# A change to a kernel

A Trainium2 kernel in raw Bass. Each change is traced through the code before it is run; then its result is given, and at the end why.

## The inputs

From the reference program:

~~~python
D_MODEL = 1024
BATCH = 1
SEQ = 512
DEPTH = 2
GRID_W = 64
CTX_LEN = 256
F32 = jnp.float32
EPS = 1e-6
NEG = -1e30
N_MOD = 9
FFN_RESIDUAL = 0.5
D_FF = 256 * math.ceil(8 * D_MODEL / 3 / 256)
HEAD_DIM = 64
A_Q_HEADS = D_MODEL // (2 * HEAD_DIM)
A_KV_HEADS = max(1, A_Q_HEADS // 4)
WINDOW = 128
BLOCK = 128
ROPE_BASE = 10000.0
R_DIM = 64
R_HEADS = D_MODEL // (2 * R_DIM)
R_CHUNK = 128
R_MIN_EXP = 5.0
A_Q_W = A_Q_HEADS * HEAD_DIM
A_KV_W = A_KV_HEADS * HEAD_DIM
R_W = R_HEADS * R_DIM
Q_WIDTHS = (A_Q_W, R_W, R_W)
KV_WIDTHS = (A_KV_W, A_KV_W, R_W, R_W)
Q_SIDE = sum(Q_WIDTHS)
IN_W = Q_SIDE + sum(KV_WIDTHS)
MIX_W = A_Q_W + R_W
HY_EMB = 33
HY_ORDER = 64
HY_SHORT = 3
HY_MAX_DECAY = math.log(1e-2) / 0.3
HY_MIN_DECAY = math.log(1e-2) / 1.5
N_EVEN = (DEPTH + 1) // 2
N_ODD = DEPTH // 2
kernel_name = 'hybrid_swa_retention_hyena_prefix_dit'
_drawn_inputs = setup_inputs
def setup_inputs(seed: int = 0) -> dict:
    key = jax.random.key(seed)
    ks = iter(jax.random.split(key, 32))
    D = D_MODEL
    def nrm(shape, s):
        return jax.random.normal(next(ks), shape, F32) * s
    expo = jnp.arange(R_HEADS, dtype=F32) + R_MIN_EXP
    decay0 = jnp.log(2.0 ** expo - 1.0)
    return {
        'x': nrm((BATCH, SEQ, D), 1.0),
        'c': nrm((BATCH, D), 1.0),
        'ctx': nrm((BATCH, CTX_LEN, D), 1.0),
        'c_ctx': nrm((D,), 1.0),
        'w_mod': nrm((DEPTH, D, N_MOD * D), 0.5 * D ** -0.5),
        'b_mod': nrm((DEPTH, N_MOD * D), 0.02),
        'norm_pre': 1.0 + nrm((DEPTH, 3, D), 0.02),
        'norm_post': 1.0 + nrm((DEPTH, 3, D), 0.02),
        'ffn_gate': nrm((DEPTH, 2, D, D_FF), D ** -0.5),
        'ffn_up': nrm((DEPTH, 2, D, D_FF), D ** -0.5),
        'ffn_down': nrm((DEPTH, 2, D_FF, D), D_FF ** -0.5),
        'mix_w_in': nrm((N_EVEN, D, IN_W), D ** -0.5),
        'attn_sink': nrm((N_EVEN, A_Q_HEADS), 0.5),
        'ret_decay': decay0 + nrm((N_EVEN, 2, R_HEADS), 0.1),
        'mix_w_out': nrm((N_EVEN, MIX_W, D), MIX_W ** -0.5),
        'hy_w_in': nrm((N_ODD, D, 3 * D), D ** -0.5),
        'hy_b_in': nrm((N_ODD, 3 * D), 0.02),
        'hy_short_w': nrm((N_ODD, HY_SHORT, 3 * D), HY_SHORT ** -0.5),
        'hy_short_b': nrm((N_ODD, 3 * D), 0.02),
        'hy_f0': nrm((N_ODD, HY_EMB, HY_ORDER), HY_EMB ** -0.5),
        'hy_fb0': nrm((N_ODD, HY_ORDER), 0.1),
        'hy_f1': nrm((N_ODD, HY_ORDER, HY_ORDER), HY_ORDER ** -0.5),
        'hy_fb1': nrm((N_ODD, HY_ORDER), 0.1),
        'hy_f2': nrm((N_ODD, HY_ORDER, HY_ORDER), HY_ORDER ** -0.5),
        'hy_fb2': nrm((N_ODD, HY_ORDER), 0.1),
        'hy_f3': nrm((N_ODD, HY_ORDER, 2 * D), 0.05 * HY_ORDER ** -0.5),
        'hy_freq': 1.0 + nrm((N_ODD, HY_ORDER), 0.02),
        'hy_bias': nrm((N_ODD, D), 1.0),
        'hy_w_out': nrm((N_ODD, D, D), D ** -0.5),
    }
def setup_inputs(seed=0):
    import zlib
    import numpy as np
    out = dict(_drawn_inputs(seed))
    spreads = {}
    factors = {'norm_pre': 3.172,
     'norm_post': 5.307,
     'attn_sink': 64.0,
     'hy_b_in': 6.024,
     'hy_short_b': 5.597,
     'hy_fb0': 4.56,
     'hy_fb1': 4.791,
     'hy_fb2': 2.941,
     'hy_freq': 8.0}
    for name, (base, spread) in spreads.items():
        noise = np.random.default_rng([zlib.crc32(name.encode()), seed]).standard_normal(out[name].shape)
        drawn = base * np.exp(spread * noise) if base else spread * noise
        out[name] = jnp.asarray(drawn.astype(out[name].dtype))
    for name, factor in factors.items():
        out[name] = (out[name] * factor).astype(out[name].dtype)
    return out
~~~

## The kernel

This version passes the check below. Parts that the changes do not touch are left out, as marked.

~~~python
from contextlib import ExitStack
import math
import numpy as np
import concourse.bass as bass
from concourse import mybir
F32 = mybir.dt.float32
F32R = mybir.dt.float32r
ALU = mybir.AluOpType
ACT = mybir.ActivationFunctionType
AX = mybir.AxisListType
P = 128
D = 1024
KT = D // P
SEQ = 512
CTX = 256
ALL = SEQ + CTX
D_FF = 2816
FT = D_FF // P
HALF_TILES = (12, 10)
HEAD = 64
# ... lines 21 to 24 left out
RING = 4
BANKS = 4
IN_TILES = 22
MASK_W = 3 * P
HB = 256
POS_TILES = 8
HID = 64
# ... lines 32 to 41 left out
WITH_CTX = AK + AV + RV + RK
ROTATED = [t for t in FIRST if t in AK + AQ + RQ]
FIRST_CTX = FIRST.index(AK[0])
FIRST_SPLITS = [()] + [(n + 3,) for n in range(1, len(FIRST) - 1)] + [()]
# ... lines 46 to 51 stand in the diff
        slots += [(rows, [a], SEQ), (ctx, [a, b], CTX), (rows, [b], SEQ)]
    return slots + [("gate", [t], SEQ) for t in RG[1:]]
SLOTS = make_slots()
LAST_SLOT = {t: s for s, (_, ts, _) in enumerate(SLOTS) for t in ts}
# ... lines 56 to 58 left out
ROT_SLOTS = [s for s, (kind, _, _) in enumerate(SLOTS) if kind == "rot"]
VAL_SLOTS = [s for s, (kind, _, _) in enumerate(SLOTS) if kind in ("val", "val_ctx")]
# ... lines 61 to 91 left out
def stepped(eng, n, body, unrolled=False):
# ... lines 93 to 101 left out
    def __init__(self, src, blocks, cols, mods=None):
        self.src, self.blocks, self.cols, self.mods = src, blocks, cols, mods
        self.first = 0
        self.unrolled = False
# ... lines 106 to 108 left out
    def __init__(self, first, layer, v, steps, who=0, other=None, after=0):
        self.first, self.layer, self.v, self.steps, self.who, self.other = first, layer, v, steps, who, other or {}
        self.after = after
# ... lines 112 to 116 left out
def build(nc, io):
    stages = []
    def stage(name, src, blocks, cols, mods=None):
        s = Stage(src, blocks, cols, mods)
        s.first = stages[-1][1].first + stages[-1][1].blocks if stages else 0
        stages.append((name, s))
        return s
    ffns = []
    for which, half0, half1 in [(0, Mods(2, 0, 2, 6), Mods(8, 0, 1, 4, 1, {0: (8, 0)})), (0, None, None)]:
# ... lines 126 to 129 left out
    for s in (ffns[0][2], ffns[0][3], ffns[1][0], ffns[1][3]):
        s.unrolled = True
    mix_in = stage("mix_in", io["mix_in"], IN_TILES, 1024)
    mix_out = stage("mix_out", io["mix_out"], KT, 1024)
    for which, half0, half1 in [(1, None, Mods(12, 1, 0, 4)), (2, Mods(16, 1, 4, 5, after=1), None)]:
        ffns.append([stage("gu", io["gate_up"][which, 0:24], 24, 1024, half0),
                     stage("dn", io["down_a"][which], 16, 768),
                     stage("gu", io["gate_up"][which, 24:44], 20, 1024, half1),
                     stage("dn", io["down_b"][which], 16, 640)])
# ... lines 139 to 149 stand in the diff
    def cols_of(b):
        return next(s.cols for _, s in stages if s.first <= b < s.first + s.blocks)
    with ExitStack() as ctx:
        def sb(name, shape, dt=F32):
            return ctx.enter_context(nc.sbuf_tensor(name, shape, dt))
        def sem(name):
            return ctx.enter_context(nc.semaphore(name))
        with ExitStack() as r:
            taper = r.enter_context(nc.sbuf_tensor("taper", [P, 4, 2, 512], F32))
            pos = r.enter_context(nc.sbuf_tensor("pos", [P, 512], F32))
# ... lines 160 to 165 left out
        with ExitStack() as r:
            h_hi = r.enter_context(nc.sbuf_tensor("h_hi", [P, KT, SEQ], F32R))
# ... lines 168 to 172 left out
        with ExitStack() as r:
            w_hi = r.enter_context(nc.sbuf_tensor("w_hi", [P, RING, 1024], F32R))
        spare_hi = sb("spare_hi", [P, RING, 1024])
        with ExitStack() as r:
            w_lo = r.enter_context(nc.sbuf_tensor("w_lo", [P, RING, 1024], F32R))
# ... lines 178 to 181 left out
        gain_out = sb("gain_out", [P, 2, 3, 2, KT])
# ... lines 183 to 187 left out
        ident = sb("ident", [P, P])
        ones = sb("ones", [P, P])
        eps = sb("eps", [P, 1])
        prod = sb("prod", [P, 2, SEQ])
        square = sb("square", [P, 2, SEQ])
        sumsq = sb("sumsq", [P, SEQ])
        rms = sb("rms", [P, 4])
# ... lines 195 to 198 left out
        warm = sb("warm", [P, 1])
        fb = sb("fb", [P, 4])
        sink = sb("sink", [P, HEADS])
        ret = sb("ret", [P, 2 * HEADS])
        log_decay = sb("log_decay", [P, 2 * HEADS])
        ls = sb("ls", [P, 6, 2 * HEADS])
# ... lines 205 to 210 stand in the diff
            def __enter__(self):
                scopes.append(ExitStack())
            def __exit__(self, *_):
                scopes.pop().close()
        def rb(name, shape, dt=F32):
            return scopes[-1].enter_context(nc.sbuf_tensor(name, shape, dt))
        with region():
            cx = rb("cx", [P, KT, CTX])
# ... lines 219 to 221 left out
            act_hi = rb("act_hi", [P, 12, SEQ], F32R)
            act_lo = rb("act_lo", [P, 12, SEQ], F32R)
            silu = square
            mod_raw = rb("mod_raw", [P, RING, 1024])
            c_row = rb("c_row", [P, D])
# ... lines 227 to 232 stand in the diff
            aq = rb("aq", [P, 4, SEQ])
            rq = rb("rq", [P, 4, SEQ])
            av = rb("av", [P, ALL // P, P])
# ... lines 236 to 289 left out
        psum = ctx.enter_context(nc.psum_tensor("psum", [P, 8, 512], F32))
        DOWN_BANK, STAT, RBC, MODP, MODT = (4, 3), 4, 5, 6, 7
        SUM_W = 64
        def sums_in(bank, tiles, col=0):
# ... lines 294 to 297 left out
        hi_split, lo_split, block_done, result_read = map(sem, ("hi_split", "lo_split", "block_done", "result_read"))
        silu_ready, act_hi_ready, act_ready = map(sem, ("silu_ready", "act_hi_ready", "act_ready"))
# ... lines 300 to 306 left out
        square_ready, square_used = sem("square_ready"), sem("square_used")
        stat_ready, rms_ready, rinv_ready, wide_ready, rbc_ready = map(
            sem, ("stat_ready", "rms_ready", "rinv_ready", "wide_ready", "rbc_ready"))
        norm_ready, full_ready, h_hi_ready, h_ready, x_ready = map(
            sem, ("norm_ready", "full_ready", "h_hi_ready", "h_ready", "x_ready"))
        stored = sem("stored")
# ... lines 313 to 332 left out
        def wait_slot(eng, s):
            if s in PARTIAL:
                eng.wait_ge(part_done, PARTIAL.index(s) + 1)
            else:
                eng.wait_ge(block_done, RING + mix_in.first + ORDER.index(SLOTS[s][1][-1]) + 1)
        side_loaded, padded, dve_step = sem("side_loaded"), sem("padded"), sem("dve_step")
# ... lines 339 to 341 left out
        scores_ready, scores_read, exp_ready, probs_ready = map(sem, ("scores_ready", "scores_read", "exp_ready", "probs_ready"))
        probs_turned, probs_t_ready, pv_done = map(sem, ("probs_turned", "probs_t_ready", "pv_done"))
# ... lines 344 to 352 left out
        hid_landed, hid_sum, hid_arg, hid_ready = map(sem, ("hid_landed", "hid_sum", "hid_arg", "hid_ready"))
        hid_step = [sem("hid_step0"), sem("hid_step1")]
        f3_landed, dft_landed, taps_sum, taps_ready = map(sem, ("f3_landed", "dft_landed", "taps_sum", "taps_ready"))
        taper_landed = [sem(f"taper_landed{i}") for i in range(4)]
        part_sum, odd_ready, filt_ready = map(sem, ("part_sum", "odd_ready", "filt_ready"))
        bias_landed, bias_in = sem("bias_landed"), sem("bias_in")
        odd_part = spare_hi[:, 2:4, :].rearrange("p b (a c) -> p (b a) c", c=512)
        filt_stored = [sem(f"filt_stored{d}") for d in range(3)]
        z_ready, mid_ready, conv_done, u_t_ready = map(sem, ("z_ready", "mid_ready", "conv_done", "u_t_ready"))
        u_turned, u_ready, filt_loaded = sem("u_turned"), sem("u_ready"), [[sem(f"filt_loaded{c}{d}") for d in range(3)] for c in range(2)]
        waves_loaded = sem("waves_loaded")
# ... lines 364 to 369 stand in the diff
        def _(sp):
            sp.dma_start(pos[:], io["pos"]).then_inc(hid_landed, 16)
            sp.dma_start(hid_w[:], io["hy_f"]).then_inc(hid_landed, 16)
            sp.dma_start(fb[:], io["hy_fb"]).then_inc(hid_landed, 16)
            sp.dma_start(c_cols[:], io["c_cols"]).then_inc(c_loaded, 16)
            sp.dma_start(f3[:], io["hy_f3"]).then_inc(f3_landed, 16)
            sp.dma_start(bias_row[0:1, :], io["hy_bias"]).then_inc(bias_landed, 16)
            for q in range(PAIRS):
                if q >= 4:
                    sp.wait_ge(taps_ready, (2, 7, 8, 6)[q - 4])
                sp.dma_start(taper[:, q % 4], io["decay"][q]).then_inc(taper_landed[q % 4], 16)
                if q == 3:
                    sp.dma_start(dft_f[:], io["dft_f"]).then_inc(dft_landed, 16)
                    sp.dma_start(x[:], io["x"]).then_inc(x_loaded, 16)
            sp.dma_start(c_row[:], io["c_rows"][0]).then_inc(c_row_loaded, 16)
            def load_block(b, rel, first, src):
                slot = (first + rel) % RING
                sp.wait_ge(lo_split, b + 1)
                sp.dma_start(raw[:, slot, 0:src.shape[-1]], src).then_inc(raw_landed[slot], 16)
            def store_filter(some):
                for n in some:
                    c, d = divmod(n, 3)
                    sp.wait_ge(filt_ready, 2 * n + 2)
                    sp.dma_start(filt_dram[c][:, d], made[:, d]).then_inc(filt_stored[d], 16)
            def run_stage(s):
                first = s.first
                def step(i, last):
                    for j in range(4):
                        load_block(first + 4 * i + j, j, first, s.src[4 * i + j])
                if s.blocks % 4 == 0:
                    stepped(sp, s.blocks // 4, step)
                else:
                    for b in range(s.blocks):
                        load_block(first + b, b, first, s.src[b])
# ... lines 404 to 415 left out
            first_stage(ffns[0][0])
            for s in ffns[0][1:] + ffns[1]:
                run_stage(s)
            run_stage(mix_in)
            run_stage(mix_out)
            for ss in ffns[2:4]:
                for s in ss:
# ... lines 423 to 434 stand in the diff
            pe.sem_inc(block_done, RING)
            pe.sem_inc(mod_used, RING)
            def three(out, w, cols, hi, lo, start, stop):
                slot, c = w
                pe.matmul(out, w_hi[:, slot, c:c + P], hi, start=start, stop=False)
                pe.matmul(out, w_hi[:, slot, c:c + P], lo, start=False, stop=False)
                return pe.matmul(out, w_lo[:, slot, c:c + P], hi, start=False, stop=stop)
# ... lines 442 to 454 left out
            def hidden(layer):
                for half in range(2):
# ... lines 457 to 460 left out
                    cols = slice(HB * half, HB * half + HB)
                    pe.matmul(psum[:, half, 0:HB], hid_w[:, layer, :], hid[:, cols] if layer else pos[:, cols],
                              start=True, stop=True).then_inc(hid_sum, 1)
            def make_taps(pairs):
                pe.wait_ge(f3_landed, 16)
                pe.wait_ge(hid_ready, 6)
                for q in pairs:
# ... lines 468 to 472 left out
                    for half in range(2):
                        rows = slice(HID * half, HID * half + HID)
# ... lines 475 to 497 left out
            def quad_hi(b0, p0, h0):
                pe.wait_ge(h_hi_ready, h0 - KT + 1)
                for j in range(4):
                    out, slot = psum[:, (p0 + j) % 4, :], (b0 + j) % RING
                    pe.matmul(out, w_hi[:, slot, 0:P], h_hi[:, 0, :], start=True, stop=False)
                    pe.matmul(out, w_lo[:, slot, 0:P], h_hi[:, 0, :], start=False, stop=False)
            def gate_up(s, T, beside=lambda i: None, paired_done=lambda: None):
                b0, p0 = s.first, at["p"]
                h0 = at["h"]
                together = 4 if s.quad else 2
                def step(i, last):
                    paired = isinstance(i, int) and i == 0
                    if paired:
                        for j in range(together):
                            pe.wait_ge(lo_split, RING + b0 + j + 1)
                            pe.wait_ge(result_read, p0 + j + 1)
                        if together == 4:
                            quad_hi(b0, p0, h0)
                        for k, j in side_by_side(together):
                            if j == 0:
                                pe.wait_ge(h_ready, h0 - KT + k + 1)
                            if together == 4 and k == 0:
                                pe.matmul(psum[:, (p0 + j) % 4, 0:T], w_hi[:, (b0 + j) % RING, 0:P], h_lo[:, 0, 0:T],
                                          start=False, stop=False)
                                continue
                            ins = three(psum[:, (p0 + j) % 4, 0:T], ((b0 + j) % RING, k * P), P, h_hi[:, k, 0:T], h_lo[:, k, 0:T],
                                        k == 0, k == KT - 1)
                            if k == KT - 1:
                                ins.then_inc(block_done, 1)
                        paired_done()
                    for j in range(together if paired else 0, 4):
                        pe.wait_ge(lo_split, RING + b0 + 4 * i + j + 1)
                        pe.wait_ge(result_read, p0 + 4 * i + j + 1)
                        bank = (p0 + j) % 4
                        slot = (b0 + j) % RING
                        for k in range(KT):
                            ins = three(psum[:, bank, 0:T], (slot, k * P), P, h_hi[:, k, 0:T], h_lo[:, k, 0:T],
                                        k == 0, k == KT - 1)
                        ins.then_inc(block_done, 1)
                        if j == 2:
                            beside(i)
                stepped(pe, s.blocks // 4, step, s.unrolled)
                at["p"] += s.blocks
                at["f"] += s.blocks // 2
            def down(s, T, tiles, beside=lambda i: None, bank_of_sums=None):
# ... lines 543 to 545 left out
                def step(i, last):
                    for dd in range(2):
                        bank = DOWN_BANK[dd]
                        if dd or not isinstance(i, int) or i:
                            pe.wait_ge(result_read, BANKS + p0 + 2 * i + dd - 1)
                        for half in range(2):
                            j = 2 * dd + half
                            slot = (b0 + j) % RING
# ... lines 554 to 611 left out
            def norm_sums(T, own, bank=STAT):
# ... lines 613 to 621 left out
                for d in range(added, KT):
                    pe.wait_ge(square_ready, KT * n + d + 1)
                    stat(square[:, d % 2, :], T, d == 0, d == KT - 1, bank).then_inc(square_used, 1)
            def norm_spread(T, bank=RBC, wide=rinv_wide):
                pe.wait_ge(wide_ready, at["norm"] + 1)
# ... lines 627 to 630 left out
            def norm(T, own):
                norm_sums(T, own)
                norm_spread(T)
            def ffn(ss, T):
                at["h"] += KT
                gate_up(ss[0], T)
                down(ss[1], T, HALF_TILES[0])
                gate_up(ss[2], T)
                down(ss[3], T, HALF_TILES[1])
                if ss[3].following:
                    fused_norm(ss[3])
# ... lines 642 to 647 stand in the diff
                def ctx_norm(i):
                    if not isinstance(i, int):
                        return
# ... lines 651 to 654 left out
                gate_up(sx[0], SEQ, ctx_norm, lambda: pe.wait_ge(filt_ready, PARTS))
                down(sx[1], SEQ, HALF_TILES[0])
# ... lines 657 to 823 left out
                def rows(t):
                    if t == 0:
                        pe.wait_ge(roped, ALL_ROT)
                        pe.wait_ge(v_ready, ALL_VAL)
                        pe.wait_ge(part_copied, len(COPY_SLOTS))
                    else:
                        pe.wait_ge(rows_copied, t)
                    for j in range(KEY_TILES):
                        ins = pe.transpose(psum[:, BANK_ROWS + j // 4, j % 4 * P:j % 4 * P + P], rk[:, t, j * P:j * P + P], ident[:, :])
                    ins.then_inc(rows_ready, 1)
# ... lines 834 to 963 left out
            def hyena():
# ... lines 965 to 1017 left out
                for n in range(4, 24):
                    b = hy_in.first + n
                    pe.wait_ge(lo_split, RING + b + 1)
                    pe.wait_ge(result_read, at["p"] + 1)
# ... lines 1022 to 1024 left out
                    ins.then_inc(block_done, 1)
# ... lines 1026 to 1035 left out
                for d in range(2):
                    pe.wait_ge(lo_split, RING + hy_out.first + d + 1)
                for k in range(KT):
                    pe.wait_ge(g_split, k + 1)
                    for d in range(2):
                        ins = three(psum[:, out_bank(d, p + d), :], ((hy_out.first + d) % RING, k * P), P, h_hi[:, k, :], h_lo[:, k, :],
                                    k == 0, k == KT - 1)
                        if k == KT - 1:
                            ins.then_inc(block_done, 1)
                at["p"] += 2
# ... lines 1046 to 1052 stand in the diff
            def split_hi(b0, i, cols):
                slot = b0 % RING
                act.wait_ge(raw_landed[slot], 16 * (i + b0 // RING + 1))
                act.wait_ge(block_done, b0 + 4 * i + 1)
                act.activation(w_hi[:, slot, 0:cols], raw[:, slot, 0:cols], ACT.Copy).then_inc(hi_split, 1)
            def ahead(s, i, rel, last):
                if last and s.first + 4 * i + rel >= total_blocks:
                    return
                cols = cols_of(s.first + 4 * i + rel) if last else s.cols
                split_hi(s.first + rel, i, cols)
            def hidden(layer):
                for half in range(2):
                    cols = slice(HB * half, HB * half + HB)
                    act.wait_ge(hid_arg, 2 * layer + half + 1)
                    act.activation(hid[:, cols], hid_arg_t[:, cols], ACT.Sin).then_inc(hid_ready, 1)
            def copy_odd(n):
# ... lines 1069 to 1071 left out
                act.activation(odd_part[:, n % 4, :], psum[:, 2 * (n % 2) + 1, :], ACT.Copy).then_inc(odd_ready, 1)
            def gate_up(s, T, beside=lambda i, j: None):
                b0, p0, f0 = s.first, at["p"], at["f"]
                def step(i, last):
                    for j in range(2):
                        if s.quad and isinstance(i, int) and i == 0:
                            ahead(s, i, 4 + j, last)
                        elif not (s is ffns[0][0] and isinstance(i, int) and (i, j) == (0, 0)):
                            ahead(s, i, 2 * j + 2, last)
                            ahead(s, i, 2 * j + 3, last)
                        bank = (p0 + 2 * j) % 4
                        act.wait_ge(block_done, RING + b0 + 4 * i + 2 * j + 1)
                        act.activation(silu[:, j, 0:T], psum[:, bank, 0:T], ACT.Silu).then_inc(silu_ready, 1)
                        act.wait_ge(result_read, BANKS + p0 + 4 * i + 2 * j + 2)
                        act.activation(act_hi[:, bass.ds(2 * i + j, 1), 0:T], prod[:, j:j + 1, 0:T],
                                       ACT.Copy).then_inc(act_hi_ready, 1)
                        beside(i, j)
                stepped(act, s.blocks // 4, step, s.unrolled)
                at["p"] += s.blocks
                at["f"] += s.blocks // 2
            def warm_root():
                act.activation(warm[:, :], eps[:, :], ACT.Sqrt)
            def gained(s, d, gain):
# ... lines 1095 to 1100 left out
                act.activation(slots[d % 2] if d else sum3, y[:, d, :], ACT.Square,
                               scale=gain[:, d:d + 1]).then_inc(gained_ready, 1)
# ... lines 1103 to 1111 left out
            def down(s, T, final, beside=lambda i, j: None, gain=None, far=False):
                n0, p0 = KT * at["norm"], at["p"]
# ... lines 1114 to 1155 left out
            def adaln_in(T, layer, i, who, hi, beside=lambda d: None):
                for d in range(KT):
                    beside(d)
                    adaln_tile(T, layer, i, who, hi, d)
                at["pre"] += 1
# ... lines 1161 to 1203 left out
            def ffn(ss, T, layer, i, who):
                adaln_in(T, layer, i, who, h_hi)
                act.activation(warm[:, :], eps[:, :], ACT.Silu)
                gate_up(ss[0], T)
                def row_again(i, dd):
                    if ss is ffns[2] and isinstance(i, int) and (i, dd) == (0, 0):
                        act.wait_ge(c_row_again, 16)
                        act.activation(c_row[:], c_row[:], ACT.Silu).then_inc(c_ready, 1)
                down(ss[1], T, False, row_again)
                gate_up(ss[2], T)
                down(ss[3], T, True, gain=gain_out[:, layer, i, who, :])
                if ss[3].following:
                    fused_norm(ss[3])
                else:
                    norm(T)
# ... lines 1219 to 1257 left out
            def split_ahead(b):
                if b + 2 < total_blocks:
                    split_hi(b + 2, 0, cols_of(b + 2))
# ... lines 1261 to 1451 left out
            def project(s, gain):
                n0, p0 = KT * at["norm"], at["p"]
# ... lines 1454 to 1471 left out
            def hyena():
# ... lines 1473 to 1488 left out
                for n in range(24):
# ... lines 1490 to 1494 left out
                    d, kind = hy_block(n)
                    col = (8, 16, 0)[kind] + d
                    act.wait_ge(block_done, RING + b + 1)
                    if n >= 2:
                        act.wait_ge(conv_done, n - 1)
                    act.activation(zp[:, n % 2, 1:SEQ + 1], psum[:, at["p"] % 4, :], ACT.Identity,
                                   bias=hy_cols[:, 0, col:col + 1]).then_inc(z_ready, 1)
# ... lines 1502 to 1508 left out
                    act.activation(dst, zp[:, n % 2, 1:SEQ + 1], ACT.Identity, bias=hy_cols[:, 4, col:col + 1],
                                   scale=hy_cols[:, 2, col:col + 1]).then_inc(mid_ready, 1)
# ... lines 1511 to 1514 left out
                act.wait_ge(block_done, RING + hy_in.first + 24)
                for d in range(KT):
                    act.wait_ge(g_ready, d + 1)
                    act.activation(h_hi[:, d, :], x0[:, d, :], ACT.Copy).then_inc(g_hi_ready, 1)
# ... lines 1519 to 1525 stand in the diff
            pending = None
            dve.memset(ones[:, :], 1.0).then_inc(zeroed, 1)
            dve.memset(eps[:, :], EPS).then_inc(zeroed, 1)
            dve.memset(c_wide[:], 0.0).then_inc(zeroed, 1)
            dve.sem_inc(lo_split, RING)
            dve.sem_inc(result_read, BANKS)
            def split_lo(b0, i, cols):
                slot = b0 % RING
                dve.wait_ge(hi_split, b0 + 4 * i + 1)
                ins = dve.tensor_tensor(w_lo[:, slot, 0:cols], raw[:, slot, 0:cols], w_hi[:, slot, 0:cols].bitcast(F32),
                                        ALU.subtract)
                ins.then_inc(lo_split, 1)
            def ahead(s, i, rel, last):
                if last and s.first + 4 * i + rel >= total_blocks:
                    return
                cols = cols_of(s.first + 4 * i + rel) if last else s.cols
# ... lines 1542 to 1545 left out
            def mod_finish(g, layer, v):
                dve.wait_ge(mod_turned, g + 1)
                turned = psum[:, MODT, 0:256].rearrange("p (h j c) -> p c j h", h=2, j=4)
                for who in range(2):
                    dst = mod[:, layer, bass.ds(v, 1), who, :].rearrange("p o (j h) -> p (o j) h", h=2)
                    bias = b_mod[:, layer, bass.ds(v, 1), :].rearrange("p o (j h) -> p (o j) h", h=2)
                    ins = dve.tensor_tensor(dst, turned[:, who], bias, ALU.add)
                ins.then_inc(mod_ready, 1)
            def mod_add(g, who, ks):
                row = c_ctx_row if who else c_row[:]
                if who:
                    dve.wait_ge(c_ready, 3)
                for k in ks:
# ... lines 1559 to 1562 left out
                    dve.scalar_tensor_tensor(src, src, 1.0, row, ALU.mult, ALU.mult,
                                             accum_out=mod_cols[:, k:k + 1]).then_inc(mod_used, 1)
# ... lines 1565 to 1616 left out
            def gain_post(layer, i, w):
                dve.wait_ge(mod_ready, MODS_FOR[layer, i, GATE])
                for who in range(2 if (layer, i) < (0, 1) else 1):
                    ins = dve.scalar_tensor_tensor(gain_out[:, layer, i, who, :], mod[:, layer, 3 * i + GATE, who, :], w,
                                                   g_post[:, layer, i, :], ALU.mult, ALU.mult)
                ins.then_inc(dve_step, 1)
# ... lines 1623 to 1652 left out
            def gate_up(s, T, beside=lambda i, j: None):
                nonlocal pending
                b0, p0, f0 = s.first, at["p"], at["f"]
                def step(i, last):
                    for j in range(2):
                        if s.quad and isinstance(i, int) and i == 0:
                            ahead(s, i, 4 + j, last)
                        elif not (s is ffns[0][0] and isinstance(i, int) and (i, j) == (0, 0)):
                            ahead(s, i, 2 * j + 2, last)
                            ahead(s, i, 2 * j + 3, last)
                        bank = (p0 + 2 * j + 1) % 4
                        dve.wait_ge(block_done, RING + b0 + 4 * i + 2 * j + 2)
                        dve.wait_ge(silu_ready, f0 + 2 * i + j + 1)
                        ins = dve.tensor_tensor(prod[:, j, 0:T], psum[:, bank, 0:T], silu[:, j, 0:T], ALU.mult)
                        ins.then_inc(result_read, 2)
                        dve.wait_ge(act_hi_ready, f0 + 2 * i + j + 1)
                        dve.wait_ge(result_read, BANKS + p0 + 4 * i + 2 * j + 2)
                        fl = bass.ds(2 * i + j, 1)
                        dve.tensor_tensor(act_lo[:, fl, 0:T], prod[:, j:j + 1, 0:T], act_hi[:, fl, 0:T].bitcast(F32),
                                          ALU.subtract).then_inc(act_ready, 1)
                        mods_of(s, i, j)
                        beside(i, j)
                stepped(dve, s.blocks // 4, step, s.unrolled)
                at["p"] += s.blocks
                at["f"] += s.blocks // 2
                pending = s.mods if s.mods and s.mods.after + s.mods.steps == s.blocks // 4 else None
# ... lines 1679 to 1796 left out
            def adaln_in(src, T, hi, lo, rinv_all=None, beside=lambda d: None):
                if rinv_all is None:
                    rinv_all = psum[:, RBC, 0:T]
                for d in range(KT + 1):
                    beside(d)
                    adaln_tile(src, T, hi, lo, rinv_all, d)
                at["pre"] += 1
# ... lines 1804 to 1841 left out
            def ffn(ss, T, layer, i, who, src, pre=None):
                gate_up(ss[0], T)
                down(ss[1], T, False)
                if ss is ffns[2]:
                    dve.wait_ge(c_ready, 4)
                gate_up(ss[2], T)
                if pre:
                    gains((layer, i, 0.5), None)
                    gain = gain_out[:, layer, i, who, :]
                    down(ss[3], T, True, gain=gain, middle=lambda: gains(None, pre))
                    fused_norm(ss[3], gain, *pre)
                    return
                down(ss[3], T, True)
                norm(T)
                gain_post(layer, i, 0.5)
                at["step"] += 1
                dve.wait_ge(dve_step, at["step"])
                adaln_out(src, T, layer, i, who)
# ... lines 1860 to 1923 left out
            def seq(ins):
                ins.then_inc(dve_step, 1)
                at["step"] += 1
                dve.wait_ge(dve_step, at["step"])
# ... lines 1928 to 1973 left out
            def split_ahead(b):
                if b + 2 < total_blocks:
                    split_lo(b + 2, 0, cols_of(b + 2))
# ... lines 1977 to 2218 left out
                def finish(t):
                    if t == 0:
                        dve.wait_ge(gate_ready, 2)
                    dve.wait_ge(ospread_ready, t + 1)
                    seq(dve.tensor_tensor(prod[:, 0, :], prod[:, 0, :], psum[:, BANK_NORM, :], ALU.mult))
                    dve.tensor_tensor(full[:, 0, :], prod[:, 0, :], silu_g[:, t, :], ALU.mult).then_inc(oval_ready, 1)
# ... lines 2225 to 2289 left out
            def hyena():
# ... lines 2291 to 2361 left out
                for n in range(24):
# ... lines 2363 to 2370 left out
                    d, kind = hy_block(n)
# ... lines 2372 to 2374 left out
                    dve.scalar_tensor_tensor(dst, zp[:, n % 2, 0:SEQ], hy_cols[:, 1, col:col + 1], dst, ALU.mult, ALU.add).then_inc(result_read, 1)
                    at["p"] += 1
                    dve.wait_ge(result_read, BANKS + at["p"])
                    dve.scalar_tensor_tensor(dst, zp[:, n % 2, 2:SEQ + 2], hy_cols[:, 3, col:col + 1], dst, ALU.mult, ALU.add).then_inc(conv_done, 1)
# ... lines 2379 to 2383 left out
                for d in range(HALF):
                    split_g(d)
                    gate(HALF + d)
                for d in range(HALF, KT):
# ... lines 2388 to 2394 stand in the diff
                for k in range(KT):
                    pool.wait_ge(mod_used, KT * g + k + 1)
                    src = io["w_rows"][layer, v, k] if rows else io["w_mod"][v, k]
                    pool.dma_start(mod_raw[:, k % RING, :], src).then_inc(mod_landed[k % RING], 16)
            def load_mods(g, layer, v0, v1, rows=True):
                with pool.Fori(v0, v1) as v:
                    load_mod(g - v0 + v, layer, v, rows)
            def swap(r0, r1):
                for r in range(r0, r1):
# ... lines 2404 to 2406 left out
                    for part in range(4):
                        dst, src = slice(32 * part, 32 * part + 32), slice(32 * (part ^ 1), 32 * (part ^ 1) + 32)
                        pool.dma_start(square[dst, r % 2, :], full[src, r % 2, :]).then_inc(swap_landed[r % 2], 16)
# ... lines 2410 to 2415 left out
            pool.wait_ge(block_done, RING + mix_in.first)
# ... lines 2417 to 2454 left out
def constants():
    t = {}
    t["ident"] = np.eye(P, dtype=np.float32)
    half = HEAD // 2
    grid_w = 64
    pos = np.arange(SEQ)
    row, col = (pos // grid_w).astype(np.float32), (pos % grid_w).astype(np.float32)
# ... lines 2462 to 2481 left out
    at = np.abs(lag)
# ... lines 2483 to 2488 left out
    order = np.arange(2 * SEQ).reshape(4, P, 2).transpose(0, 2, 1).reshape(2, SEQ)
    emb = np.concatenate([tt[None], np.cos(fw), -np.sin(fw)], 0).astype(np.float32)
    t["pos"] = np.zeros((P, SEQ), np.float32)
    for half in range(2):
# ... lines 2493 to 2510 left out
def tiles(w):
# ... lines 2512 to 2515 left out
def layout(inp):
# ... lines 2517 to 2528 left out
    for l in range(2):
        for j in range(2):
            pair = np.stack([tiles(a["ffn_gate"][l, j]), tiles(a["ffn_up"][l, j])], 1)
            gu.append(pair.reshape(2 * FT, P, D))
            down = a["ffn_down"][l, j].reshape(FT, P, KT, P).transpose(2, 1, 0, 3)
            n = HALF_TILES[0]
# ... lines 2535 to 2540 stand in the diff
    o["hy_out"] = tiles(a["hy_w_out"][0])
    o["sink"] = np.broadcast_to(a["attn_sink"][0][None], (P, HEADS))
    o["ret"] = np.broadcast_to(a["ret_decay"][0].reshape(1, 2 * HEADS), (P, 2 * HEADS))
# ... lines 2544 to 2546 left out
    o["hy_bias"] = a["hy_bias"][0].reshape(1, D)
    o["hy_f"] = np.zeros((P, 3, P), np.float32)
    for half in range(2):
        at = HID * half
        for n, f in enumerate((a["hy_f0"][0], a["hy_f1"][0], a["hy_f2"][0])):
            o["hy_f"][at:at + f.shape[0], n, at:at + HID] = f
    o["hy_f3"] = np.concatenate([a["hy_f3"][0][:, D:], a["hy_f3"][0][:, :D]], 0)
    o["hy_fb"] = np.tile(np.stack([a["hy_fb0"][0], a["hy_fb1"][0], a["hy_fb2"][0], a["hy_freq"][0]], -1), (2, 1))
    o.update(constants())
    return {k: np.ascontiguousarray(v) for k, v in o.items()}
def kernel(**inputs):
    import concourse.bacc as bacc
    from concourse.bass_utils import run_bass_kernel_spmd
    nc = bacc.Bacc("TRN2", target_bir_lowering=False, num_devices=1)
# ... lines 2561 to 2568 stand in the diff
~~~

## The check

Each version is built for the chip and then run in the instruction-level simulator with its race detector on. The run must end, and the outputs must be finite and agree with the reference within bounds. A version can fail by a data race, a semaphore race, a deadlock, NaN or inf, wrong values, a read of memory that it has not written, or a refusal by the build. The simulator fills memory that was never written with NaN and refuses most reads of bytes that still belong to an earlier tile. The race detector takes semaphore waits and drains, with what follows from them, as order. Queue order serves between TensorE's matmuls and transposes, except in the row-tile case below; on another engine it does not order a compute instruction's write after an earlier compute instruction's read, whatever the distance. It also counts as data races, when nothing orders them, two engines on one PSUM bank and 32-partition quadrant, reads included; two matmuls from different row tiles of one tiling mode into one bank and quadrant; and two Pool instructions in which different Q7 cores both read or both write the same 16 partitions, the cores being counted from each operand's start partition. A wait on an engine's compute instruction covers its earlier compute instructions. Most reads of SBUF or PSUM bytes last written under another tensor's name are refused, padding included.

## Change 1, to the kernel above

~~~diff
--- before.py
+++ after.py
@@ -46,6 +46,8 @@
 KEY_TILES = ALL // P
 PAIRS_QK = HEADS // 2 * (SEQ // P)
 CHUNKS = SEQ // P
+TOKENS = SEQ // P
+LAST_GROUP = 4
 def make_slots():
     slots = [("rot", [t], SEQ) for t in RQ[3:]]
     for (a, b), rows, ctx in ((RK[0:2], "rot", "keys"), (RK[2:4], "rot", "keys"), (RV[0:2], "val", "val_ctx"), (RV[2:4], "val", "val_ctx")):
@@ -139,11 +141,11 @@
     hy_in = stage("hy_in", io["hy_in"], 24, 1024)
     hy_out = stage("hy_out", io["hy_out"], KT, 1024)
     ffns.append([stage("gu", io["gate_up"][3, 0:24], 24, 1024),
-                 stage("dn", io["down_a"][3], 16, 768),
+                 stage("dn", io["down_rows"][0:12], 12, 1024),
                  stage("gu", io["gate_up"][3, 24:44], 20, 1024),
-                 stage("dn", io["down_b"][3], 16, 640)])
+                 stage("dn", io["down_rows"][12:22], 10, 1024)])
     total_blocks = stages[-1][1].first + stages[-1][1].blocks
-    ffns[3][0].unrolled = True
+    ffns[3][0].unrolled = ffns[4][0].unrolled = True
     for s, following in ((mix_out, ffns[2][0]), (ffns[2][3], ffns[3][0]), (ffns[3][3], hy_in), (hy_out, ffns[4][0])):
         s.following, following.quad = following, True
         s.unrolled = True
@@ -205,6 +207,7 @@
         stats = sb("stats", [P, 2, 8])
         small = sb("small", [P, 6, 4])
         kept_ms, rms2, rinv2 = small[:, 0, :], small[:, 1, :], small[:, 2, :]
+        gain_dram = nc.dram_tensor("gain_dram", (KT, P), F32).ap()
         filt_dram = nc.dram_tensor("filt_dram", (2, P, 3, 4, 512), F32).ap()
         scopes = []
         class region:
@@ -227,6 +230,8 @@
             kept_ctx = rb("kept_ctx", [P, CTX])
             mod_row = kept_ctx
             kept_rinv = y[:, 0:2, CTX:SEQ]
+            y_rows = y[:].rearrange("p (t a) c -> p t (a c)", t=TOKENS)
+            gain_row = cx[:, 0:4, :].rearrange("p a c -> p (a c)")
         with region():
             rv = rb("rv", [P, ALL // P, 512])
             rk = rb("rk", [P, 4, ALL])
@@ -364,6 +369,13 @@
         uf_sum, uf_ready, product_step, yf_ready = map(sem, ("uf_sum", "uf_ready", "product_step", "yf_ready"))
         back_ready, g_ready, g_hi_ready, g_split = map(sem, ("back_ready", "g_ready", "g_hi_ready", "g_split"))
         osq_ready, osum_ready, orms_ready, oval_ready = map(sem, ("osq_ready", "osum_ready", "orms_ready", "oval_ready"))
+        x_turned, x_rows_ready, row_summed, y_rows_ready = map(sem, ("x_turned", "x_rows_ready", "row_summed", "y_rows_ready"))
+        row_root, out_ready, last_gain, gain_out_there, gain_row_loaded = map(
+            sem, ("row_root", "out_ready", "last_gain", "gain_out_there", "gain_row_loaded"))
+        row_sums, row_rinv = small[:, 3, :], small[:, 4, :]
+        x_rows = [x[:, :, t * P:t * P + P] for t in range(TOKENS)]
+        def rows_bank(t, half, first):
+            return 2 * t + half if first else (2 * t + half + 4) % 8
         LOADS = 6
         block = ctx.enter_context(nc.Block())
         @block.sync
@@ -423,12 +435,17 @@
                     run_stage(s)
             run_stage(hy_in)
             run_stage(hy_out)
-            for s in ffns[4]:
+            run_stage(ffns[4][0])
+            sp.wait_ge(last_gain, 1)
+            sp.dma_start(gain_dram.rearrange("k p -> p k"), gain_out[:, 1, 2, 0, :], allow_slow_non_contiguous=True).then_inc(gain_out_there, 16)
+            sp.wait_ge(gain_out_there, 16)
+            sp.dma_start(gain_row, gain_dram.rearrange("(o k) p -> o (k p)", o=1).to_broadcast([P, D])).then_inc(gain_row_loaded, 16)
+            for s in ffns[4][1:]:
                 run_stage(s)
-            for d in range(KT):
-                sp.wait_ge(x_ready, 48 + d + 1)
-                sp.dma_start(io["out"][:, d], x[:, d, :]).then_inc(stored, 16)
-            sp.wait_ge(stored, 16 * KT)
+            for t in range(TOKENS):
+                sp.wait_ge(out_ready, t + 1)
+                sp.dma_start(io["out"][t], y_rows[:, t, :]).then_inc(stored, 16)
+            sp.wait_ge(stored, 16 * TOKENS)
         @block.tensor
         def _(pe):
             at = {"p": 0, "f": 0, "norm": 0, "h": 0, "fused": 0}
@@ -642,6 +659,52 @@
                 else:
                     keep_busy(5)
                     norm(T, 1)
+            def down_rows(s, tiles, first):
+                b0, p0, f0 = s.first, at["p"], at["f"] - tiles
+                group = tiles if first else tiles - LAST_GROUP
+                order = [2, 3, 0, 1] if first else range(TOKENS)
+                def row(t, half, f):
+                    slot = (b0 + f) % RING
+                    bank, cols, width = rows_bank(t, half, first), slice(t * P, t * P + P), slice(half * SEQ, half * SEQ + SEQ)
+                    pe.matmul(psum[:, bank, :], act_hi[:, f, cols], w_hi[:, slot, width], start=(f == 0), stop=False)
+                    pe.matmul(psum[:, bank, :], act_lo[:, f, cols], w_hi[:, slot, width], start=False, stop=False)
+                    return pe.matmul(psum[:, bank, :], act_hi[:, f, cols], w_lo[:, slot, width], start=False, stop=(f == tiles - 1))
+                for f in range(group):
+                    pe.wait_ge(lo_split, RING + b0 + f + 1)
+                    pe.wait_ge(act_ready, f0 + f + 1)
+                    last = f == tiles - 1
+                    for t in range(TOKENS) if last else order:
+                        for half in range(2):
+                            if f == 0 and rows_bank(t, half, first) < BANKS:
+                                pe.wait_ge(result_read, p0 + rows_bank(t, half, first) + 1)
+                            ins = row(t, half, f)
+                            if last and (t, half) < (TOKENS - 1, 1):
+                                ins.then_inc(row_summed, 1)
+                    ins.then_inc(block_done, 1)
+                for t in range(0 if first else TOKENS):
+                    for half in range(2):
+                        for f in range(group, tiles):
+                            if (t, half) == (0, 0):
+                                pe.wait_ge(lo_split, RING + b0 + f + 1)
+                                pe.wait_ge(act_ready, f0 + f + 1)
+                            ins = row(t, half, f)
+                            if (t, half) == (TOKENS - 1, 1) and f < tiles - 1:
+                                ins.then_inc(block_done, 1)
+                        ins.then_inc(row_summed, 1)
+                at["p"] += KT
+            def turn_x(i):
+                for d in (2 * i - 2, 2 * i - 1) if 1 <= i <= KT // 2 else ():
+                    if i > 1:
+                        pe.wait_ge(x_rows_ready, d - 1)
+                    for t in range(TOKENS):
+                        ins = pe.transpose(psum[:, BANKS + d % 2, t * P:t * P + P], x[:, d, t * P:t * P + P], ident[:, :])
+                    ins.then_inc(x_turned, 1)
+            def last_ffn(ss):
+                at["h"] += KT
+                gate_up(ss[0], SEQ, turn_x)
+                down_rows(ss[1], HALF_TILES[0], True)
+                gate_up(ss[2], SEQ)
+                down_rows(ss[3], HALF_TILES[1], False)
             def first_ffns():
                 sx, sc = ffns[0:2]
                 at["h"] += KT
@@ -1046,7 +1109,7 @@
             hyena()
             project(hy_out, 2)
             fused_norm(hy_out)
-            ffn(ffns[4], SEQ)
+            last_ffn(ffns[4])
         @block.scalar
         def _(act):
             at = {"p": 0, "f": 0, "norm": 0, "xr": 0, "pre": 0, "stat": 0, "fused": 0}
@@ -1519,7 +1582,33 @@
             hyena()
             project(hy_out, gain_out[:, 1, 1, 0, :])
             fused_norm(hy_out)
-            ffn(ffns[4], SEQ, 1, 2, 0)
+            def down_rows(s, tiles):
+                for f in range(tiles):
+                    split_ahead(s.first + f)
+                at["p"] += KT
+            def last_ffn(ss):
+                def keep_x(i, j):
+                    if j == 1 and 1 <= i <= KT // 2:
+                        for d in (2 * i - 2, 2 * i - 1):
+                            act.wait_ge(x_turned, d + 1)
+                            act.activation(x[:, d, :], psum[:, BANKS + d % 2, :], ACT.Copy).then_inc(x_rows_ready, 1)
+                adaln_in(SEQ, 1, 2, 0, h_hi)
+                act.activation(warm[:, :], eps[:, :], ACT.Silu)
+                gate_up(ss[0], SEQ, keep_x)
+                down_rows(ss[1], HALF_TILES[0])
+                gate_up(ss[2], SEQ)
+                down_rows(ss[3], HALF_TILES[1])
+                warm_root()
+                for t in range(TOKENS):
+                    act.wait_ge(y_rows_ready, 2 * t + 2)
+                    if t:
+                        act.wait_ge(row_root, t)
+                    act.activation(square[:].rearrange("p a c -> p (a c)"), y_rows[:, t, :], ACT.Square,
+                                   accum_out=row_sums[:, t:t + 1]).then_inc(square_ready, 1)
+                    act.wait_ge(square_ready, KT * at["norm"] + t + 1)
+                    act.activation(rms[:, t:t + 1], row_sums[:, t:t + 1], ACT.Sqrt, bias=eps[:, 0:1],
+                                   scale=1.0 / D).then_inc(row_root, 1)
+            last_ffn(ffns[4])
         @block.vector
         def _(dve):
             at = {"p": 0, "f": 0, "norm": 0, "xr": 0, "pre": 0, "step": 0, "z": 3, "fused": 0}
@@ -2388,7 +2477,50 @@
                     split_g(d)
             hyena()
             mixer_out(hy_out, 1)
-            ffn(ffns[4], SEQ, 1, 2, 0, x)
+            def down_rows(s, tiles, finish):
+                b0 = s.first
+                for f in range(tiles):
+                    split_ahead(b0 + f)
+                for t in range(TOKENS):
+                    for half in range(2):
+                        finish(t, half)
+                at["p"] += KT
+            def last_ffn(ss):
+                def keep(t, half):
+                    if (t, half) < (TOKENS - 1, 1):
+                        dve.wait_ge(row_summed, 2 * t + half + 1)
+                    else:
+                        dve.wait_ge(block_done, RING + ss[1].first + HALF_TILES[0])
+                    dve.tensor_copy(y_rows[:, t, half * SEQ:half * SEQ + SEQ], psum[:, rows_bank(t, half, True), :]).then_inc(result_read, 1)
+                def finish(t, half):
+                    out = y_rows[:, t, half * SEQ:half * SEQ + SEQ]
+                    dve.wait_ge(row_summed, KT - 1 + 2 * t + half + 1)
+                    dve.tensor_tensor(out, psum[:, rows_bank(t, half, False), :], out, ALU.add).then_inc(y_rows_ready, 1)
+                    if half == 0:
+                        return
+                    scaled = prod[:].rearrange("p a c -> p (a c)")
+                    if t == 0:
+                        dve.wait_ge(gain_row_loaded, 16)
+                        dve.wait_ge(x_rows_ready, KT)
+                    else:
+                        dve.wait_ge(out_ready, t)
+                    dve.wait_ge(y_rows_ready, 2 * t + 2)
+                    dve.tensor_tensor(scaled, y_rows[:, t, :], gain_row, ALU.mult).then_inc(dve_step, 1)
+                    at["step"] += 1
+                    dve.wait_ge(row_root, t + 1)
+                    seq(dve.reciprocal(row_rinv[:, t:t + 1], rms[:, t:t + 1]))
+                    rows = lambda v: v.rearrange("p (d c) -> p d c", d=KT)
+                    dve.scalar_tensor_tensor(rows(y_rows[:, t, :]), rows(scaled), row_rinv[:, t:t + 1], x_rows[t],
+                                             ALU.mult, ALU.add).then_inc(out_ready, 1)
+                gain_post(1, 2, 0.5)
+                at["step"] += 1
+                dve.wait_ge(dve_step, at["step"])
+                dve.sem_inc(last_gain, 1)
+                gate_up(ss[0], SEQ)
+                down_rows(ss[1], HALF_TILES[0], keep)
+                gate_up(ss[2], SEQ)
+                down_rows(ss[3], HALF_TILES[1], finish)
+            last_ffn(ffns[4])
         @block.gpsimd
         def _(pool):
             def load_mod(g, layer, v, rows=True):
@@ -2535,6 +2667,7 @@
             for out, part, per in ((da, down[:, :, :n], n // 2), (db, down[:, :, n:], (FT - n) // 2)):
                 out.append(part.reshape(KT, P, 2, per, P).transpose(0, 2, 1, 3, 4).reshape(2 * KT, P, per * P))
     o["gate_up"], o["down_a"], o["down_b"] = np.stack(gu), np.stack(da), np.stack(db)
+    o["down_rows"] = a["ffn_down"][1, 1].reshape(FT, P, D)
     o["mix_in"] = tiles(a["mix_w_in"][0])[ORDER]
     o["mix_out"] = tiles(a["mix_w_out"][0])
     o["hy_in"] = tiles(a["hy_w_in"][0])[[t * KT + d for d, t in ((d, (1, 2, 0)[kind]) for d, kind in map(hy_block, range(24)))]]
@@ -2561,8 +2694,8 @@
     arrays = layout(inputs)
     io = {k: nc.dram_tensor(f"in_{k}", v.shape, mybir.dt.from_np(v.dtype), kind="ExternalInput").ap()
           for k, v in arrays.items()}
-    io["out"] = nc.dram_tensor("out", (P, KT, SEQ), F32, kind="ExternalOutput").ap()
+    io["out"] = nc.dram_tensor("out", (TOKENS, P, D), F32, kind="ExternalOutput").ap()
     build(nc, io)
     r = run_bass_kernel_spmd(nc, [{f"in_{k}": v for k, v in arrays.items()}], core_ids=[0])
     got = r.results[0]["out"]
-    return np.ascontiguousarray(got.transpose(2, 1, 0).reshape(1, SEQ, D))
+    return np.ascontiguousarray(got.reshape(1, SEQ, D))
~~~

### Trace

1. The hunks in order.
 - Constants TOKENS=4 and LAST_GROUP=4.
 - The last ffn's down stages become 12 and 10 blocks of 1024 columns from `down_rows`; `ffns[4][0]` is unrolled.
 - `gain_dram` is added, with views `y_rows` of y and `gain_row` of cx.
 - Nine semaphores, `row_sums`, `row_rinv`, `x_rows` and `rows_bank` are added.
 - SP: gain round trip through DRAM, then four stores from `y_rows`.
 - PE: `down_rows`, `turn_x`, `last_ffn`.
 - ACT: `split_ahead` loops, `keep_x`, the row squares and roots.
 - DVE: `keep`, `finish`, and an early `gain_post`.
 - Host: `down_rows` layout, `out` as (4,128,1024), no final transpose.

2. Layout. `down_rows[f]` holds 128 hidden rows by 1024 outputs. `act_hi[:, f, cols]` as stationary gives tokens t*128.. on partitions, and the moving operand `w_hi[:, slot, width]` is 512 wide, one bank. The second stage uses act tiles 0..9 with blocks 12..21, which matches `gate_up` writing `2 * i + j` from 0. Both operands are F32R. `x` holds feature d*128+p on partitions. Its transposes put token t*128+p on the partition and feature c at t*128+c, so `x_rows[t]` is [P,8,128] in feature order. `y_rows[:, t, :]` is 1024 long. The values line up.

3. `turn_x` runs with i=1 to 5, as integers since the stage is unrolled: i=1 gives d=0,1; i=4 gives d=6,7. Banks are 4 and 5. d=2 waits `x_rows_ready` 1, d=7 waits 6: the copy of d-2 is complete. Could x be overwritten while adaln still reads it? PE has waited `h_ready` for all eight k in step 0 before any transpose, and ACT waits `x_turned` d+1. Does bank 5 still hold the inverse rms for a DVE read? The same `h_ready` waits cover that. ACT's `keep_x(i)` needs only PE's step i, and PE's step i+1 needs only `keep_x(i)`: no cycle.

4. First `down_rows`, f=0, order t=2,3,0,1: banks 4,5,6,7,0,1,2,3. Banks 4 and 5 were last read by ACT for d=6,7 in step 4, and no direct wait on `x_rows_ready` stands here. PE waits `lo_split` RING+b0+1. That block is split in step 5, j=1 (rel 4). DVE's split waited `hi_split`, an ACT instruction later than `keep_x(4)`. The order follows from that chain.

5. Banks 0..3 wait `result_read` p0+bank+1. This names the right earlier reader when p0 is a multiple of 4. The gate stages add 24 or 20, the row stages 8 and hyena 24; the mixer's total lies in lines left out. With p0 aligned, bank 3 waits p0+4, all gate reads done. Whether p0 is aligned cannot be settled from the printed lines, so this stays a residual risk.

6. Counts in the first stage. At f=11, seven `row_summed` increments come from (0,0)..(3,0), and the eighth matmul group increments `block_done` to RING+first+12, which the last `keep` waits for. The waits are 1..7. Eight `result_read` increments match `at["p"] += KT`. Second stage: `row_summed` goes 8..15 and `finish` waits 7+2t+half+1 = 8..15. They agree.

7. `block_done` in the second stage: f=0..5 increments six times. Then (3,1) gives three more, for f=6,7,8. The tenth block has none. Who needs it? The last split, block 9, waits for block 5 to be released. That is inside the group, so PE at (0,0) can obtain blocks 6..9 before releasing any. No hang.

8. Splits. Gate step 5 splits rel 24 and 25, the down stage's blocks 0 and 1. `split_ahead` with f=0..11 reaches b0+13, that is blocks 0 and 1 of the next gate, which continues at rel 2. The last stage stops at `total_blocks`. All widths are 1024. SP's 12 blocks step by 4; the 10 take the plain loop with slot (first+b)%4. DVE does all splits before `keep`; PE needs no `keep` to reach f=11, so this advances.

9. Second gate on banks 0..3: its first wait is p0+1 after adding 8, so five keeps are done, covering banks 0..3. The second `down_rows` starts on banks 4..7; the gate's later `result_read` waits cover keeps 4..7. Banks 0..3 wait as in step 5. Partial sums in `y_rows` are read in `finish` after DVE's own gate waits on `result_read`, so the read-after-write is covered.

10. `finish` at t=0. `prod` was last read by ACT and by DVE's `act_lo` instruction. PE waited the last `act_ready`, and DVE waits `row_summed` from PE, closing the write after read. The multiply increments `dve_step` and `seq` waits past it, so `scaled` is complete and `y_rows` read before the last write. ACT's square has read `y_rows` before `row_root` t+1. For t=1, `out_ready` 1 frees `scaled`. SP stores after `out_ready`. `x_rows_ready` 8 covers the moved x.

11. ACT's squares write 1024 elements into `square`, whose earlier silu readers precede `y_rows_ready`. ACT waits `square_ready` at KT*norm+t+1, matching eight per norm as in PE's `KT * n + d + 1`; how fused norms count is in lines left out. The next square waits `row_root` t.

12. `gain_row` is cx storage. The writer is SP's DMA after `last_gain`, which DVE raises after waiting on its gain and after the hyena output is mixed. It is read only after `gain_row_loaded` 16, under cx's name. The DRAM write is awaited through `gain_out_there` 16 before it is read back, as the Trainium skill's DMA page requires ("Two DMAs through the same engine are not ordered"). `last_gain` comes before DVE's gate work, so SP does not stall for ever.

13. Nine more semaphores must fit in the 256 on the core, of which some are reserved; the total cannot be formed here. SBUF does not grow.

14. No fault follows from the printed lines. The riskiest new access is the first down stage's write to banks 4 and 5 after ACT's copies, closed by the `lo_split` to `hi_split` chain; next is the alignment of p0. The forecast is a pass, with a bank race as the leading alternative.

Verdict before the run: it passes the check (chance of passing: 73 in 100).

### Result

The version passed the check. It also gave the right result on a Trainium2 chip.

## Why change 1 passed

A near version failed with a semaphore race:

~~~text
SemaphoreRace: PE (I-11571) increments semaphore 106:block_done from 405 to 406 and is not ordered after Activation (I-15014)'s wait for it >= 403, which can be met by PE (I-11492) (incremented it to 403) and also by this update: on hardware the wait may pass after either.
~~~

From that version to this one:

~~~diff
--- before.py
+++ after.py
@@ -679,7 +679,7 @@
                                 pe.wait_ge(result_read, p0 + rows_bank(t, half, first) + 1)
                             ins = row(t, half, f)
-                            if last:
+                            if last and (t, half) < (TOKENS - 1, 1):
                                 ins.then_inc(row_summed, 1)
-                    pe.sem_inc(block_done, 1) if last else ins.then_inc(block_done, 1)
+                    ins.then_inc(block_done, 1)
                 for t in range(0 if first else TOKENS):
                     for half in range(2):
@@ -2488,9 +2488,12 @@
             def last_ffn(ss):
                 def keep(t, half):
-                    dve.wait_ge(row_summed, 2 * t + half + 1)
+                    if (t, half) < (TOKENS - 1, 1):
+                        dve.wait_ge(row_summed, 2 * t + half + 1)
+                    else:
+                        dve.wait_ge(block_done, RING + ss[1].first + HALF_TILES[0])
                     dve.tensor_copy(y_rows[:, t, half * SEQ:half * SEQ + SEQ], psum[:, rows_bank(t, half, True), :]).then_inc(result_read, 1)
                 def finish(t, half):
                     out = y_rows[:, t, half * SEQ:half * SEQ + SEQ]
-                    dve.wait_ge(row_summed, KT + 2 * t + half + 1)
+                    dve.wait_ge(row_summed, KT - 1 + 2 * t + half + 1)
                     dve.tensor_tensor(out, psum[:, rows_bank(t, half, False), :], out, ALU.add).then_inc(y_rows_ready, 1)
                     if half == 0:
~~~

The place most easily broken is the release of the last block in the first row stage. In `down_rows`, `ins.then_inc(block_done, 1)` sits on the final matmul of f=11, so the count reaches 406 only once PE has finished reading that block. With a stage start of 390, that is RING+390+12. The near version used `pe.sem_inc(block_done, 1) if last`, whose increment does not belong to any matmul.

The message names it: PE's update from 405 to 406 is not ordered after ACT's wait for 403. That wait is `split_hi` for block 402. It protects the slot of block 398, whose f=8 matmul makes the count 403. An update free to land early could stand in for f=8 and let ACT overwrite `w_hi` while PE reads it.

The rule is stated by the Trainium skill's PSUM page: attach the increment to the producing engine instruction, since a sequencer increment can fire while a matmul is still in flight. The message agrees. That matmul now carries `block_done`, so it no longer raises `row_summed`. Hence seven increments, `KT - 1` in `finish`, and the last `keep`, on bank 7, waiting for `RING + ss[1].first + HALF_TILES[0]`, which is 406. Corruption on a chip by the near version was not run.

The trace in hindsight. The forecast was right. Step 6 decided it: seven `row_summed`, the eighth group on `block_done`, then waits 8 to 15, all of which recount correctly. It matched the counts but did not ask what completes before each increment, the property the near version lacked. Steps 5, 11 and 13 left open the alignment of p0, the norm count behind `square_ready` and the semaphore total, all resting on left-out lines; the pass settles them for the build and the checker. The separate chip result also came out right.

To carry over. When a matmul's completion increment is moved or split between two semaphores, check that every count guarding reuse of its buffers is raised by the matmul itself, a later compute instruction of its engine or a drain, and not by a standalone `sem_inc` with no covering wait or drain before it, then recount every wait on the semaphore that lost an increment.
